# A change to a kernel

A Trainium2 kernel in Tile for eight cores. Each change is traced through the code before it is run; then its result is given, and at the end why.

## The reference

~~~python
import math
import jax, jax.numpy as jnp
from jax import lax
import numpy as np
D_MODEL = 1024
BATCH = 1
SEQ = 256
DEPTH = 1
CHUNK = 64
CONV_DIM = D_MODEL // 2
CONV_WIDTH = 3
ATTN_HEADS = 8
HEAD_DIM = 64
ATTN_DIM = ATTN_HEADS * HEAD_DIM
Q_BLOCK = 128
IN_SPLITS = (CONV_DIM, CONV_DIM, CONV_DIM, ATTN_DIM, ATTN_DIM, ATTN_DIM, ATTN_HEADS, D_MODEL, D_MODEL)
IN_COLS = sum(IN_SPLITS)
N_EXPERTS = 32
TOP_K = 4
D_FF = D_MODEL
SWIGLU_ALPHA = 1.702
SWIGLU_LIMIT = 7.0
ROUTE_BLOCK = 256
RMS_EPS = 1e-5
kernel_name = "hybrid_gated_conv_fox_moe_block"
def rmsnorm(x, g):
    xf = x.astype(jnp.float32)
    y = xf * lax.rsqrt(jnp.mean(xf * xf, axis=-1, keepdims=True) + RMS_EPS)
    return y.astype(x.dtype) * g
def split_cols(u):
    idx = np.cumsum(IN_SPLITS)[:-1].tolist()
    return jnp.split(u, idx, axis=-1)
def short_gated_conv(b_gate, c_gate, xc, conv_w):
    u = c_gate * xc
    S = u.shape[1]
    up = jnp.pad(u, ((0, 0), (CONV_WIDTH - 1, 0), (0, 0)))
    conv = sum(conv_w[j] * up[:, j:j + S] for j in range(CONV_WIDTH))
    return b_gate * conv
def forgetting_attention(q, k, v, logf):
    Bsz, S, H, Dh = q.shape
    nb = S // Q_BLOCK
    scale = 1.0 / math.sqrt(Dh)
    c = jnp.cumsum(logf, axis=1).transpose(0, 2, 1)
    kh = k.transpose(0, 2, 1, 3)
    vh = v.transpose(0, 2, 1, 3)
    qb = q.reshape(Bsz, nb, Q_BLOCK, H, Dh).transpose(1, 0, 3, 2, 4)
    cb = c.reshape(Bsz, H, nb, Q_BLOCK).transpose(2, 0, 1, 3)
    key_pos = jnp.arange(S)
    def block(args):
        qi, ci, i = args
        q_pos = i * Q_BLOCK + jnp.arange(Q_BLOCK)
        s = jnp.einsum('bhqd,bhkd->bhqk', qi, kh).astype(jnp.float32) * scale
        s = s + (ci[..., :, None] - c[:, :, None, :])
        s = jnp.where(key_pos[None, :] <= q_pos[:, None], s, -jnp.inf)
        p = jax.nn.softmax(s, axis=-1).astype(vh.dtype)
        return jnp.einsum('bhqk,bhkd->bhqd', p, vh)
    o = lax.map(block, (qb, cb, jnp.arange(nb)))
    return o.transpose(1, 0, 3, 2, 4).reshape(Bsz, S, H * Dh)
def moe_ffn(h, w_router, b_router, w_gate_up, b_gate_up, w_down, b_down):
    N, D = h.shape
    logits = (h @ w_router + b_router).astype(jnp.float32)
    top_val, top_idx = lax.top_k(logits, TOP_K)
    gates = jax.nn.softmax(top_val, axis=-1)
    M = N * TOP_K
    flat_e = top_idx.reshape(-1)
    flat_tok = (jnp.arange(M) // TOP_K).astype(jnp.int32)
    flat_w = gates.reshape(-1)
    order = jnp.argsort(flat_e, stable=True)
    sorted_e = flat_e[order]
    counts = jnp.bincount(flat_e, length=N_EXPERTS)
    padded = ((counts + ROUTE_BLOCK - 1) // ROUTE_BLOCK) * ROUTE_BLOCK
    start = jnp.cumsum(counts) - counts
    pend = jnp.cumsum(padded)
    pstart = pend - padded
    dest = pstart[sorted_e] + (jnp.arange(M) - start[sorted_e])
    n_blocks = -(-M // ROUTE_BLOCK) + N_EXPERTS
    P = n_blocks * ROUTE_BLOCK
    slot_tok = jnp.full((P,), N, jnp.int32).at[dest].set(flat_tok[order])
    slot_w = jnp.zeros((P,), h.dtype).at[dest].set(flat_w[order].astype(h.dtype))
    block_e = jnp.minimum(jnp.searchsorted(pend, jnp.arange(n_blocks) * ROUTE_BLOCK, side='right'), N_EXPERTS - 1)
    h_pad = jnp.concatenate([h, jnp.zeros((1, D), h.dtype)], axis=0)
    xs = h_pad[slot_tok].reshape(n_blocks, ROUTE_BLOCK, D)
    def expert_block(args):
        xb, e = args
        gu = xb @ w_gate_up[e] + b_gate_up[e]
        x_glu, x_lin = jnp.split(gu, 2, axis=-1)
        x_glu = jnp.minimum(x_glu, SWIGLU_LIMIT)
        x_lin = jnp.clip(x_lin, -SWIGLU_LIMIT, SWIGLU_LIMIT)
        act = (x_glu * jax.nn.sigmoid(SWIGLU_ALPHA * x_glu)) * (x_lin + 1.0)
        return act @ w_down[e] + b_down[e]
    ys = lax.map(expert_block, (xs, block_e)).reshape(P, D)
    out = jnp.zeros((N + 1, D), h.dtype).at[slot_tok].add(ys * slot_w[:, None])
    return out[:N]
def setup_float32(seed: int = 0) -> dict:
    key = jax.random.key(0)
    ks = jax.random.split(key, 16)
    f32 = jnp.float32
    nrm = lambda k, shp, s: jax.random.normal(k, shp, f32) * s
    return {
        "x": nrm(ks[0], (BATCH, SEQ, D_MODEL), 1.0),
        "g_mix": 1.0 + nrm(ks[1], (D_MODEL,), 0.02),
        "w_in": nrm(ks[2], (D_MODEL, IN_COLS), D_MODEL ** -0.5),
        "conv_w": nrm(ks[3], (CONV_WIDTH, CONV_DIM), CONV_WIDTH ** -0.5),
        "b_f": 3.0 + nrm(ks[4], (ATTN_HEADS,), 0.5),
        "w_conv_o": nrm(ks[5], (CONV_DIM, D_MODEL), CONV_DIM ** -0.5),
        "w_attn_o": nrm(ks[6], (ATTN_DIM, D_MODEL), ATTN_DIM ** -0.5),
        "w_out": nrm(ks[7], (D_MODEL, D_MODEL), D_MODEL ** -0.5),
        "g_ffn": 1.0 + nrm(ks[8], (D_MODEL,), 0.02),
        "w_router": nrm(ks[9], (D_MODEL, N_EXPERTS), D_MODEL ** -0.5),
        "b_router": nrm(ks[10], (N_EXPERTS,), 0.01),
        "w_gate_up": nrm(ks[11], (N_EXPERTS, D_MODEL, 2 * D_FF), D_MODEL ** -0.5),
        "b_gate_up": nrm(ks[12], (N_EXPERTS, 2 * D_FF), 0.01),
        "w_down": nrm(ks[13], (N_EXPERTS, D_FF, D_MODEL), D_FF ** -0.5),
        "b_down": nrm(ks[14], (N_EXPERTS, D_MODEL), 0.01),
        "g_final": 1.0 + nrm(ks[15], (D_MODEL,), 0.02),
    }
def reference_float32(x, g_mix, w_in, conv_w, b_f, w_conv_o, w_attn_o, w_out, g_ffn, w_router, b_router, w_gate_up, b_gate_up, w_down, b_down, g_final):
    Bsz, S, D = x.shape
    for _ in range(DEPTH):
        h = rmsnorm(x, g_mix)
        u = h @ w_in
        cb, cc, cx, q, k, v, fl, gc, ga = split_cols(u)
        y_conv = short_gated_conv(cb, cc, cx, conv_w) @ w_conv_o
        logf = jax.nn.log_sigmoid((fl + b_f).astype(jnp.float32))
        hs = (Bsz, S, ATTN_HEADS, HEAD_DIM)
        o = forgetting_attention(q.reshape(hs), k.reshape(hs), v.reshape(hs), logf)
        y_attn = o @ w_attn_o
        mixed = jax.nn.sigmoid(gc) * y_conv + jax.nn.sigmoid(ga) * y_attn
        x = x + mixed @ w_out
        h2 = rmsnorm(x, g_ffn).reshape(Bsz * S, D)
        x = x + moe_ffn(h2, w_router, b_router, w_gate_up, b_gate_up, w_down, b_down).reshape(Bsz, S, D)
    return rmsnorm(x, g_final)
_drawn_inputs = setup_float32
def setup_float32(seed=0):
    import zlib
    import numpy as np
    out = dict(_drawn_inputs(seed))
    spreads = {}
    factors = {'b_gate_up': 8.0, 'b_down': 8.0, 'g_final': 2.861}
    for name, (base, spread) in spreads.items():
        noise = np.random.default_rng([zlib.crc32(name.encode()), seed]).standard_normal(out[name].shape)
        drawn = base * np.exp(spread * noise) if base else spread * noise
        out[name] = __import__('jax').numpy.asarray(drawn.astype(out[name].dtype))
    for name, factor in factors.items():
        out[name] = (out[name] * factor).astype(out[name].dtype)
    return out
def setup_inputs():
    return {k: jnp.asarray(v).astype(jnp.bfloat16) for k, v in setup_float32(0).items()}
def reference(**inputs):
    out = reference_float32(**{k: v.astype(jnp.float32) for k, v in inputs.items()})
    return jax.tree.map(lambda v: v.astype(jnp.bfloat16), out)
~~~

## The kernel

This version passes the check below.

~~~python
import numpy as np
import ml_dtypes
import concourse.bass as bass
import concourse.tile as tile
from concourse import mybir
ALL = ("core_a", "core_b", "hbm")
F32 = mybir.dt.float32
BF = mybir.dt.bfloat16
U32 = mybir.dt.uint32
ALU = mybir.AluOpType
AF = mybir.ActivationFunctionType
AX = mybir.AxisListType
GROUPS = [list(range(8))]
D = 1024
S = 256
NE = 4
CAP = 64
BIG = 16384.0
def input_shard_spec():
    return {
        "conv_w": (None, ALL),
        "b_f": (ALL,),
        "w_conv_o": (None, ALL),
        "w_attn_o": (None, ALL),
        "w_out": (None, ALL),
        "w_router": (ALL, None),
        "w_gate_up": (ALL, None, None),
        "b_gate_up": (ALL, None),
        "w_down": (ALL, None, None),
        "b_down": (ALL, None),
    }
def _constants():
    p = np.arange(128)
    ident = np.eye(128, dtype=np.float32)
    mask = np.where(p[None, :] <= p[:, None], 0.0, -1e30)
    k = np.arange(256)
    nu = np.where(p[:, None] <= k[None, :], -1.0, 0.0)
    strict = np.where(p[:, None] < p[None, :], 1.0, 0.0)
    pp, tt, qq = (p % 64) // 4, (p // 2) % 2, p % 2
    perm = np.zeros((128, 256), np.float32)
    for h in range(2):
        perm[p, h * 128 + pp * 8 + tt * 4 + h * 2 + qq] = 1.0
    cbf = np.concatenate([ident, mask, nu, strict, perm], axis=1).astype(ml_dtypes.bfloat16)
    blk = np.where(p[:, None] // 4 == p[None, :] // 4, 1.0 / D, 0.0)
    tab = np.zeros((8, 128, 204), np.float32)
    for r in range(8):
        tab[r, :, 0:128] = blk
        tab[r, :, 128:192] = np.arange(CAP) - BIG
        tab[r, :, 192:196] = 4 * r + np.arange(4)
        oh = ident[:, 16 * r : 16 * r + 16].astype(ml_dtypes.bfloat16)
        tab[r, :, 196:204] = np.ascontiguousarray(oh).view(np.float32)
    return cbf, tab
def kernel(tc, ins, outs):
    nc = tc.nc
    out = outs[0][:, :, :]
    ins = {k: a[tuple(slice(None) for _ in a.shape)] for k, a in ins.items()}
    v, s, g, pe, sy = nc.vector, nc.scalar, nc.gpsimd, nc.tensor, nc.sync
    cbf_np, tab_np = _constants()
    cbf_d = nc.inline_tensor(cbf_np, name="cbf")
    tab_d = nc.inline_tensor(tab_np, name="tab")
    x = ins["x"][0]
    w_in = ins["w_in"]
    SP = mybir.EngineType.SP
    with (
        tc.sbuf_pool(name="c", bufs=1) as c,
        tc.sbuf_pool(name="w", bufs=27) as wp,
        tc.sbuf_pool(name="t", bufs=2) as tp,
        tc.psum_pool(name="ps", bufs=4) as ps,
    ):
        pid = sy.partition_id()
        pid_g = g.partition_id()
        def t1(shape, dt, name):
            return c.tile(shape, dt, name=name)
        x_sb = t1([128, 2, D], BF, "x_sb")
        cbf = t1([128, 896], BF, "cbf_sb")
        bf_sb = t1([128, 1], BF, "bf_sb")
        vecs = t1([24, 128], BF, "vecs")
        wm = t1([128, 8, 648], BF, "wm")
        woc = t1([128, 8, 128], BF, "woc")
        wo = t1([128, 8, 128], BF, "wo")
        xs = t1([128, 2, 128], BF, "xs")
        wr = t1([128, 32], BF, "wr")
        br = t1([128, 32], BF, "br")
        tab = t1([128, 204], F32, "tab")
        bgu = t1([64, 128], BF, "bgu")
        bd = t1([NE, D], BF, "bd")
        gfin = t1([128, 256], BF, "gfin")
        ones = t1([128, 128], BF, "ones")
        nh = t1([128, 2], F32, "nh")
        up = t1([128, 258], F32, "up")
        sel = t1([128, 1032], BF, "sel")
        v.memset(vecs[:], 0.0)
        s.dma_start(out=vecs[0:8, :], in_=ins["g_mix"].rearrange("(k p) -> k p", p=128))
        s.dma_start(out=vecs[8:16, :], in_=ins["g_ffn"].rearrange("(k p) -> k p", p=128))
        g.dma_start(out=vecs[18:21, 64:128], in_=ins["conv_w"])
        g.dma_start(out=bf_sb[:], in_=ins["b_f"].partition_broadcast(128))
        g.dma_start(out=vecs[16:17, :], in_=ins["g_ffn"].rearrange("(k p) -> k p", p=128)[bass.ds(pid_g, 1), :])
        v.memset(ones[:], 1.0)
        v.memset(nh[:], -0.5)
        v.memset(up[64:128, 0:2], 0.0)
        v.memset(sel[:], 0.0)
        w3 = w_in.rearrange("(k p) n -> p k n", p=128)
        def win(dst, n, src, mult):
            sy.dma_start(out=wm[:, :, dst : dst + n], in_=w3[:, :, bass.ds(pid * mult + src, n)])
        with tc.manual_schedule(engines={SP}):
            sy.dma_start(out=x_sb[:], in_=x.rearrange("(p t) d -> p t d", t=2))
            sy.dma_start(out=cbf[:], in_=cbf_d[:, :])
            win(640, 1, 3072, 1)
            win(576, 64, 2560, 64)
            win(0, 64, 1536, 64)
            win(64, 64, 512, 64)
            win(128, 64, 2048, 64)
            win(192, 64, 1024, 64)
            win(256, 64, 0, 64)
            win(320, 128, 3080, 128)
            win(448, 128, 4104, 128)
            sy.dma_start(out=woc[0:64], in_=ins["w_attn_o"].rearrange("(r p) n -> p r n", p=64))
            sy.dma_start(out=woc[64:128], in_=ins["w_conv_o"].rearrange("(r p) n -> p r n", p=64))
            sy.dma_start(out=wo[:], in_=ins["w_out"].rearrange("(k p) n -> p k n", p=128))
            sy.dma_start(
                out=xs[:], in_=x.rearrange("(p t) d -> p t d", t=2)[:, :, bass.ds(pid * 128, 128)]
            )
            sy.dma_start(out=wr[:], in_=ins["w_router"])
            hist = []
            def stream(shape, src):
                wt = wp.tile([128, 2048], BF, name="wt")
                n = shape[0] * shape[1]
                dst = wt[:, 0:n].rearrange("p (k n) -> p k n", k=shape[0])
                i = sy.dma_start(out=dst, in_=src.rearrange("(k p) n -> p k n", p=128))
                back = 3
                if len(hist) >= back:
                    tc.add_manual_dep(
                        i.ins,
                        hist[-back].ins.name,
                        mybir.DependencyInfo(mybir.DependencyClass.Sync, mybir.DependencyReason.DATA),
                        reason="few in flight",
                    )
                hist.append(i)
                return dst
            def load_gu(e):
                gu_t[e] = [stream((1, 2048), ins["w_gate_up"][e, k * 128 : (k + 1) * 128, :])[:, 0, :] for k in range(8)]
            def load_dn(e):
                row = {}
                if e < NE - 1:
                    for j in range(4):
                        d = stream((2, 1024), ins["w_down"][e, j * 256 : (j + 1) * 256, :])
                        for i in range(2):
                            for h in range(2):
                                row[2 * j + i, h] = d[:, i, h * 512 : h * 512 + 512]
                else:
                    for h in range(2):
                        for k0, n in ((0, 4), (4, 2), (6, 2)):
                            d = stream((n, 512), ins["w_down"][e, k0 * 128 : (k0 + n) * 128, h * 512 : h * 512 + 512])
                            for i in range(n):
                                row[k0 + i, h] = d[:, i, :]
                dn_t[e] = row
            gu_t, dn_t = {}, {}
            load_gu(0)
            for e in range(NE):
                if e + 1 < NE:
                    load_gu(e + 1)
                load_dn(e)
        g.dma_start(out=br[:], in_=ins["b_router"].partition_broadcast(128))
        g.dma_start(out=tab[:], in_=tab_d[:, :, :].rearrange("r p e -> p r e")[:, bass.ds(pid_g, 1), :].rearrange("p r e -> p (r e)"))
        g.dma_start(out=bgu[:], in_=ins["b_gate_up"].rearrange("e (m p) -> (e m) p", p=128))
        g.dma_start(out=bd[:], in_=ins["b_down"])
        g.dma_start(
            out=gfin[:],
            in_=ins["g_final"].rearrange("(q c) -> q c", q=4).unsqueeze(0).to_broadcast([32, 4, 256]),
        )
        ident = cbf[:, 0:128]
        mask = cbf[:, 128:256]
        nu = cbf[:, 256:512]
        strict = cbf[:, 512:640]
        perm = cbf[:, 640:896]
        blk = tab[:, 0:128]
        iotam = tab[:, 128:192]
        ids = tab[:, 192:196]
        oh16 = tab[:, 196:204].bitcast(BF)
        def psa(shape, dt=F32):
            return ps.tile(shape, dt, tag="a", name="psa")
        def psb(shape, dt=F32):
            return ps.tile(shape, dt, tag="b", name="psb")
        junk = t1([128, D], BF, "junk")
        junk2 = t1([128, D], BF, "junk2")
        ssq = t1([128, 2], F32, "ssq")
        s.activation(ssq[:], nh[:], AF.Exp)
        s.activation(junk[:], x_sb[:, 0, :], AF.Square, accum_out=ssq[:, 0:1])
        v.tensor_tensor_reduce(junk2[:], x_sb[:, 1, :], x_sb[:, 1, :], 1.0, 0.0, ALU.mult, ALU.add, ssq[:, 1:2])
        rs1 = t1([128, 2], F32, "rs1")
        v.tensor_scalar(rs1[:], ssq[:], 1.0 / D, 1e-5, ALU.mult, ALU.add)
        g.tensor_tensor(rs1[:], rs1[:], nh[:, 0:rs1.shape[1]], ALU.pow)
        xn = t1([128, 2, D], BF, "xn")
        for t in range(2):
            v.tensor_scalar(xn[:, t, :], x_sb[:, t, :], rs1[:, t : t + 1], None, ALU.mult)
        vtp = psa([128, 24], BF)
        pe.transpose(vtp[:], vecs[:], ident[0:24, 0:24])
        vT = t1([128, 24], F32, "vT")
        v.tensor_copy(vT[:], vtp[:])
        gmf = vT[:, 0:8]
        gff = vT[:, 8:16]
        gfsf = vT[:, 16:17]
        bff = t1([128, 1], F32, "bff")[:]
        v.tensor_copy(bff, bf_sb[:])
        cwf = vT[:, 18:21]
        hT = t1([128, 8, 256], BF, "hT")
        for k2 in range(2):
            tr = psb([128, 4, 256], BF)
            for kk in range(4):
                for t in range(2):
                    k = k2 * 4 + kk
                    pe.transpose(tr[:, kk, t * 128 : (t + 1) * 128], xn[:, t, k * 128 : (k + 1) * 128], ident)
            for kk in range(4):
                k = k2 * 4 + kk
                ho = hT[:, k, :].rearrange("q (p t) -> q t p", t=2)
                hi = tr[:, kk, :].rearrange("q (t p) -> q t p", t=2)
                if kk % 2 == 0:
                    v.tensor_scalar(ho, hi, gmf[:, k : k + 1], None, ALU.mult)
                else:
                    s.activation(ho, hi, AF.Copy, scale=gmf[:, k : k + 1])
        vf = psb([128, 2, 65])
        for t in range(2):
            for k in range(8):
                pe.matmul(vf[:, t, :], hT[:, k, t * 128 : (t + 1) * 128], wm[:, k, 576:641], start=(k == 0), stop=(k == 7))
        def proj(c0):
            o = psa([128, 256])
            for k in range(8):
                pe.matmul(o[:], wm[:, k, c0 : c0 + 128], hT[:, k, :], start=(k == 0), stop=(k == 7))
            return o
        z = t1([128, 2], F32, "z")
        v.tensor_scalar(z[:], vf[:, :, 64], bff, None, ALU.add)
        az = t1([128, 2], F32, "az")
        v.scalar_tensor_tensor(az[:], z[:], -1.0, z[:], ALU.mult, ALU.max)
        ez = t1([128, 2], F32, "ez")
        s.activation(ez[:], az[:], AF.Exp, scale=-1.0)
        lz = t1([128, 2], F32, "lz")
        s.activation(lz[:], ez[:], AF.Ln, bias=1.0)
        lf = t1([128, 2], F32, "lf")
        v.scalar_tensor_tensor(lf[:], z[:], 0.0, lz[:], ALU.min, ALU.subtract)
        lf4 = t1([128, 4], BF, "lf4")
        v.tensor_copy(lf4[:, 0:2], lf[:])
        v.tensor_tensor(lf4[:, 2:4], lf[:], lf4[:, 0:2], ALU.subtract)
        lfb = t1([128, 4, 128], BF, "lfb")
        v.tensor_copy(lfb[:], lf4[:].unsqueeze(2).to_broadcast([128, 4, 128]))
        vsb = t1([128, 2, 64], BF, "vsb")
        v.tensor_copy(vsb[:], vf[:, :, 0:64])
        qcc = proj(0)
        kcx = proj(128)
        xcb = proj(192)
        qT = t1([64, 256], BF, "qT")
        kT = t1([64, 256], BF, "kT")
        s.activation(qT[:], qcc[0:64, :], AF.Copy, scale=0.125)
        s.activation(kT[:], kcx[0:64, :], AF.Copy)
        ccs = t1([128, 256], F32, "ccs")
        s.activation(ccs[64:128, :], qcc[64:128, :], AF.Copy)
        v.tensor_tensor(up[64:128, 2:258], ccs[64:128, :], kcx[64:128, :], ALU.mult)
        a0 = t1([128, 256], F32, "a0")
        a1 = t1([128, 256], F32, "a1")
        snd1 = t1([128, 256], BF, "snd1")
        v.tensor_scalar(a0[64:128, :], up[64:128, 0:256], cwf[64:128, 0:1], None, ALU.mult)
        v.scalar_tensor_tensor(a1[64:128, :], up[64:128, 1:257], cwf[64:128, 1:2], a0[64:128, :], ALU.mult, ALU.add)
        v.scalar_tensor_tensor(a0[64:128, :], up[64:128, 2:258], cwf[64:128, 2:3], a1[64:128, :], ALU.mult, ALU.add)
        v.tensor_tensor(snd1[64:128, :], a0[64:128, :], xcb[64:128, :], ALU.mult)
        pT0 = psb([128, 2, 128], BF)
        pT1 = psb([128, 128], BF)
        pn = []
        for qt in range(2):
            nk = 128 * (qt + 1)
            sc = psb([128, nk])
            pe.matmul(sc[:], qT[:, qt * 128 : qt * 128 + 128], kT[:, 0:nk], start=True, stop=False)
            for hl in range(2):
                pe.matmul(sc[:], lfb[:, 2 * hl, :], nu[:, 0:nk], start=False, stop=False)
                if qt == 1:
                    pe.matmul(sc[:, 128:256], lfb[:, 2 * hl + 1, :], nu[:, 0:128], start=False, stop=False)
            pe.matmul(sc[:, nk - 128 : nk], ident, mask, start=False, stop=True)
            nm = t1([128, 1], F32, f"nm{qt}")
            v.reduce_max(nm[:], sc[:], axis=AX.X, negate=True)
            pr = t1([128, nk], BF, f"pr{qt}")
            sm = t1([128, 1], F32, f"sm{qt}")
            s.activation(pr[:], sc[:], AF.Exp, bias=nm[:], accum_out=sm[:])
            v.reciprocal(sm[:], sm[:])
            pnq = t1([128, nk], BF, f"pn{qt}")
            v.tensor_scalar(pnq[:], pr[:], sm[:], None, ALU.mult)
            pn.append(pnq)
            pe.transpose(pT0[:, qt, :], pnq[:, 0:128], ident)
            if qt == 1:
                pe.transpose(pT1[:], pnq[:, 128:256], ident)
        pt0 = t1([128, 256], BF, "pt0")
        pt1 = t1([128, 128], BF, "pt1")
        v.tensor_copy(pt0[:], pT0[:].rearrange("p a b -> p (a b)"))
        s.activation(pt1[:], pT1[:], AF.Copy)
        oT = psb([64, 256])
        pe.matmul(oT[:], vsb[:, 0, :], pt0[:], start=True, stop=False)
        pe.matmul(oT[:, 128:256], vsb[:, 1, :], pt1[:], start=False, stop=True)
        v.tensor_copy(snd1[0:64, :], oT[:])
        def gather8(send, recv, pat, mode):
            with tc.collective(replica_groups=GROUPS, shared_outs=[recv], sems=1) as cc:
                (sem,) = cc.sems
                inc = cc.remote_dma_broadcast_einops(recv, send, remote_sem=sem, **{mode: pat})
                cc.wait_inc(sem, inc, acquire=[recv])
        rc1 = t1([128, 8, 256], BF, "rc1")
        gather8(snd1[:], rc1[:], "R p f -> S p R f", "repeat")
        gcp = proj(320)
        gap = proj(448)
        tg = t1([128, 2, 256], F32, "tg")
        s.activation(tg[:, 0, :], gcp[:], AF.Tanh, scale=0.5)
        s.activation(tg[:, 1, :], gap[:], AF.Tanh, scale=0.5)
        v.tensor_scalar(tg[:], tg[:], 0.5, 0.5, ALU.mult, ALU.add)
        yc = psa([128, 256])
        ya = psa([128, 256])
        for r in range(8):
            pe.matmul(ya[:], woc[0:64, r, :], rc1[0:64, r, :], start=(r == 0), stop=(r == 7))
        for r in range(8):
            pe.matmul(yc[:], woc[64:128, r, :], rc1[64:128, r, :], start=(r == 0), stop=(r == 7))
        m0 = t1([128, 256], F32, "m0")
        m1 = t1([128, 256], F32, "m1")
        snd2 = t1([128, 256], BF, "snd2")
        v.tensor_tensor(m1[:], tg[:, 1, :], ya[:], ALU.mult)
        v.tensor_tensor(m0[:], tg[:, 0, :], yc[:], ALU.mult)
        v.tensor_tensor(
            snd2[:].rearrange("q (t p) -> q p t", t=2),
            m0[:].rearrange("q (p t) -> q p t", t=2),
            m1[:].rearrange("q (p t) -> q p t", t=2),
            ALU.add,
        )
        rc2 = t1([128, 8, 256], BF, "rc2")
        gather8(snd2[:], rc2[:], "R p f -> S p R f", "repeat")
        x2T = psa([128, 256])
        for t in range(2):
            pe.matmul(x2T[:, t * 128 : t * 128 + 128], xs[:, t, :], ident, start=(t == 0), stop=False)
        for r in range(8):
            pe.matmul(x2T[:], wo[:, r, :], rc2[:, r, :], start=False, stop=(r == 7))
        x2 = psa([128, 2, 128])
        pe.matmul(x2[:], ident, xs[:], start=True, stop=False)
        for r in range(8):
            for t in range(2):
                pe.matmul(x2[:, t, :], rc2[:, r, t * 128 : t * 128 + 128], wo[:, r, :], start=False, stop=(r == 7 and t == 1))
        xf = t1([128, 256], F32, "xf")
        v.tensor_scalar(xf[:], x2T[:], gfsf, None, ALU.mult)
        xhi = t1([128, 256], BF, "xhi")
        v.tensor_copy(xhi[:], xf[:])
        xlo = t1([128, 256], BF, "xlo")
        v.tensor_tensor(xlo[:], xf[:], xhi[:], ALU.subtract)
        snd3 = t1([128, 194], F32, "snd3")
        snd3b = snd3[:].bitcast(BF)
        lgp = psb([128, 2, 32])
        for t in range(2):
            pe.matmul(lgp[:, t, :], xhi[:, t * 128 : t * 128 + 128], wr[:], start=True, stop=False)
            pe.matmul(lgp[:, t, :], xlo[:, t * 128 : t * 128 + 128], wr[:], start=False, stop=True)
        for t in range(2):
            s.activation(junk[:, 0:128], x2[:, t, :], AF.Square, accum_out=snd3[:, 192 + t : 193 + t])
        s.activation(snd3b[:, 0:256], x2[:].rearrange("p a b -> p (a b)"), AF.Copy)
        v.tensor_copy(snd3[:, 128:192], lgp[:].rearrange("p a b -> p (a b)"))
        rc3 = t1([128, 8, 194], F32, "rc3")
        gather8(snd3[:], rc3[:], "R p f -> S p R f", "repeat")
        xg = rc3[:].rearrange("p r f -> p (r f)").bitcast(BF).rearrange("p (r f) -> p r f", r=8)
        lg = t1([128, 66], F32, "lg")
        v.tensor_reduce(lg[:], rc3[:, :, 128:194].rearrange("p r f -> p f r"), AX.X, ALU.add)
        rst = t1([128, 2], F32, "rst")
        v.tensor_scalar(rst[:], lg[:, 64:66], 1.0 / D, 1e-5, ALU.mult, ALU.add)
        g.tensor_tensor(rst[:], rst[:], nh[:, 0:rst.shape[1]], ALU.pow)
        brf = t1([128, 32], F32, "brf")
        v.tensor_copy(brf[:], br[:])
        logit = t1([128, 2, 32], F32, "logit")
        v8 = t1([128, 2, 8], F32, "v8")
        i8 = t1([128, 2, 8], U32, "i8")
        for t in range(2):
            v.scalar_tensor_tensor(logit[:, t, :], lg[:, t * 32 : t * 32 + 32], rst[:, t : t + 1], brf[:], ALU.mult, ALU.add)
            v.max(v8[:, t, :], logit[:, t, :])
            v.max_index(i8[:, t, :], v8[:, t, :], logit[:, t, :])
        i4 = t1([128, 2, 4], F32, "i4")
        v.tensor_copy(i4[:], i8[:, :, 0:4])
        eq = t1([128, 2, NE, 4], F32, "eq")
        for t in range(2):
            v.tensor_tensor(
                eq[:, t],
                i4[:, t, :].unsqueeze(1).to_broadcast([128, NE, 4]),
                ids.unsqueeze(2).to_broadcast([128, NE, 4]),
                ALU.is_equal,
            )
        mk = t1([128, 2, NE], F32, "mk")
        v.tensor_reduce(mk[:], eq[:], AX.X, ALU.add)
        mkb = t1([128, 2, NE], BF, "mkb")
        v.tensor_copy(mkb[:], mk[:])
        pos = psb([128, 2, NE])
        pe.matmul(pos[:, 0, :], strict, mkb[:, 0, :], start=True, stop=True)
        pe.matmul(pos[:, 1, :], ones[:], mkb[:, 0, :], start=True, stop=False)
        pe.matmul(pos[:, 1, :], strict, mkb[:, 1, :], start=False, stop=True)
        posm = t1([128, 2, NE], F32, "posm")
        v.scalar_tensor_tensor(posm[:], mk[:], -BIG, pos[:], ALU.mult, ALU.add)
        og = t1([128, 2, NE, CAP], BF, "og")
        for t in range(2):
            for e in range(NE):
                v.tensor_scalar(og[:, t, e, :], iotam, posm[:, t, e : e + 1], rst[:, t : t + 1], ALU.is_equal, ALU.mult)
        xe = hT
        for k2 in range(4):
            gp = psa([128, 2, NE * CAP])
            for kk in range(2):
                k = 2 * k2 + kk
                for t in range(2):
                    pe.matmul(
                        gp[:, kk, :],
                        xg[:, k, t * 128 : t * 128 + 128],
                        og[:, t].rearrange("p e j -> p (e j)"),
                        start=(t == 0),
                        stop=(t == 1),
                    )
            for kk in range(2):
                k = 2 * k2 + kk
                if kk == 0:
                    v.tensor_scalar(xe[:, k, :], gp[:, kk, :], gff[:, k : k + 1], None, ALU.mult)
                else:
                    s.activation(xe[:, k, :], gp[:, kk, :], AF.Copy, scale=gff[:, k : k + 1])
        nv = t1([128, 2], F32, "nv")
        v.tensor_scalar(nv[:], v8[:, :, 0], -1.0, None, ALU.mult)
        e4 = t1([128, 2, 4], F32, "e4")
        es = t1([128, 2], F32, "es")
        for t in range(2):
            s.activation(e4[:, t, :], v8[:, t, 0:4], AF.Exp, bias=nv[:, t : t + 1], accum_out=es[:, t : t + 1])
        v.reciprocal(es[:], es[:])
        gt = t1([128, 2, NE], F32, "gt")
        gte = t1([128, 2, NE, 4], F32, "gte")
        for t in range(2):
            v.scalar_tensor_tensor(
                gte[:, t],
                eq[:, t],
                es[:, t : t + 1],
                e4[:, t, :].unsqueeze(1).to_broadcast([128, NE, 4]),
                ALU.mult,
                ALU.mult,
            )
        v.tensor_reduce(gt[:], gte[:], AX.X, ALU.add)
        gtb = t1([128, 2, NE], BF, "gtb")
        v.tensor_copy(gtb[:], gt[:])
        gth = t1([128, 2, NE], F32, "gth")
        v.tensor_scalar(gth[:], gt[:], 0.5, None, ALU.mult)
        pg = t1([128, 2, NE, CAP], BF, "pg")
        for t in range(2):
            for e in range(NE):
                v.tensor_scalar(pg[:, t, e, :], iotam, posm[:, t, e : e + 1], gth[:, t, e : e + 1], ALU.is_equal, ALU.mult)
        gTp = psa([NE, 2, 128], BF)
        for t in range(2):
            pe.transpose(gTp[:, t, :], gtb[:, t, :], ident)
        gT = t1([NE, 2, 128], BF, "gT")
        s.activation(gT[:], gTp[:], AF.Copy)
        sT = t1([128, 2, 2, 128], BF, "sT")
        sTp = psa([128, 2, 2, 128], BF)
        for e2 in range(2):
            for t in range(2):
                pe.transpose(sTp[:, e2, t, :], pg[:, t, 2 * e2 : 2 * e2 + 2, :].rearrange("p e j -> p (e j)"), ident)
        s.activation(sT[:], sTp[:], AF.Copy)
        comb = [[psb([128, 512]) for h in range(2)] for t in range(2)]
        for t in range(2):
            for h in range(2):
                pe.matmul(comb[t][h][:], gT[:, t, :], bd[:, h * 512 : h * 512 + 512], start=True, stop=False, skip_group_check=True)
        def gate_up(e):
            pg_ = psa([128, 8, CAP])
            pu_ = psa([128, 8, CAP])
            for h, o in ((0, pg_), (1, pu_)):
                pe.matmul(
                    o[:],
                    bgu[:],
                    ident[0:64, e * 16 + h * 8 : e * 16 + h * 8 + 8].unsqueeze(2).to_broadcast([64, 8, CAP]),
                    start=True,
                    stop=False,
                    skip_group_check=True,
                )
            for k in range(8):
                for h, o in ((0, pg_), (1, pu_)):
                    for m in range(8):
                        pe.matmul(
                            o[:, m, :],
                            gu_t[e][k][:, h * 1024 + m * 128 : h * 1024 + m * 128 + 128],
                            xe[:, k, e * CAP : (e + 1) * CAP],
                            start=False,
                            stop=(k == 7 and m == 7),
                            skip_group_check=True,
                        )
            gg = tp.tile([128, 8, CAP], F32, name="gg")
            th = tp.tile([128, 8, CAP], F32, name="th")
            uu = tp.tile([128, 8, CAP], F32, name="uu")
            act = tp.tile([128, 8, CAP], BF, name="act")
            v.tensor_scalar(gg[:], pg_[:], 7.0, None, ALU.min)
            s.activation(th[:], gg[:], AF.Tanh, scale=0.851)
            v.tensor_scalar(uu[:], pu_[:], 7.0, -7.0, ALU.min, ALU.max)
            v.scalar_tensor_tensor(uu[:], uu[:], 1.0, gg[:], ALU.add, ALU.mult)
            v.scalar_tensor_tensor(act[:], th[:], 1.0, uu[:], ALU.add, ALU.mult)
            return act
        ys = {}
        def down(e, act, h):
            if (e // 2, h) not in ys:
                ys[e // 2, h] = tp.tile([128, 512], BF, name=f"y{h}")
            y = ys[e // 2, h]
            r = slice((e % 2) * 64, (e % 2) * 64 + 64)
            yp = psa([128, 512])
            for k in range(8):
                pe.matmul(yp[r, :], act[:, k, :], dn_t[e][k, h], start=(k == 0), stop=(k == 7))
            if h == 0:
                v.tensor_copy(y[r, :], yp[r, :])
            else:
                s.activation(y[r, :], yp[r, :], AF.Copy)
        def combine(e2, h):
            for t in range(2):
                pe.matmul(comb[t][h][:], sT[:, e2, t, :], ys[e2, h][:], start=False, stop=(e2 == 1), skip_group_check=True)
        snd4 = x_sb[:].rearrange("p h (g c) -> p (h g) c", g=4)
        rc4 = [xn[0:64].rearrange("p t (q c) -> p (t q) c", q=4), rc2[0:64]]
        def send_half(h):
            for t in range(2):
                dst = snd4[:, h * 4 + t * 2 : h * 4 + t * 2 + 2, :].rearrange("p a b -> p (a b)")
                if t == 0:
                    v.tensor_copy(dst, comb[t][h][:])
                else:
                    s.activation(dst, comb[t][h][:], AF.Copy)
            gather8(snd4[:, h * 4 : h * 4 + 4, :], rc4[h], "R (S p) g c -> S (p g) R c", "rearrange")
        def fold(h):
            for r in range(8):
                pe.matmul(
                    red[:], perm[0:64, h * 128 : h * 128 + 128], rc4[h][:, r, :], start=False, stop=(h == 1 and r == 7), skip_group_check=True
                )
        v.tensor_copy(
            sel[:].rearrange("p (g x) -> p g x", x=129)[:, :, 0:128:8], oh16.unsqueeze(1).to_broadcast([128, 8, 16])
        )
        with tc.manual_schedule(engines={mybir.EngineType.PE}):
            act = {0: gate_up(0)}
            act[1] = gate_up(1)
            for h in range(2):
                down(0, act[0], h)
            act[2] = gate_up(2)
            for h in range(2):
                down(1, act[1], h)
            act[3] = gate_up(3)
            for h in range(2):
                combine(0, h)
            for h in range(2):
                down(2, act[2], h)
            red = psa([128, 256])
            for gi in range(8):
                t, q = gi // 4, gi % 4
                pe.matmul(
                    red[:].rearrange("p (r c) -> p r c", r=2),
                    sel[:, gi * 128 : gi * 128 + 128],
                    xg[:, 2 * q : 2 * q + 2, t * 128 : t * 128 + 128],
                    start=(gi == 0),
                    stop=False,
                    skip_group_check=True,
                )
            down(3, act[3], 0)
            combine(1, 0)
            send_half(0)
            down(3, act[3], 1)
            combine(1, 1)
            send_half(1)
            fold(0)
            fold(1)
        fs = t1([128, 1], F32, "fs")
        s.activation(junk[:, 0:256], red[:], AF.Square, accum_out=fs[:])
        rp = psa([128, 1])
        pe.matmul(rp[:], blk, fs[:], start=True, stop=True)
        rf = t1([128, 1], F32, "rf")
        v.tensor_scalar(rf[:], rp[:], 1e-5, None, ALU.add)
        g.tensor_tensor(rf[:], rf[:], nh[:, 0:rf.shape[1]], ALU.pow)
        snd5 = t1([128, 256], BF, "snd5")
        v.scalar_tensor_tensor(snd5[:], red[:], rf[:], gfin[:], ALU.mult, ALU.mult)
        rc5 = rc1
        gather8(snd5[:], rc5[:], "R p f -> S p R f", "repeat")
        sy.dma_start(out=out[0].rearrange("(s p t) (q c) -> (p t q) s c", t=2, s=8, q=4), in_=rc5[:])
~~~

## The check

Each version is built for the chip and then run in the instruction-level simulator with its race detector on. The run must end, and the outputs must be finite and agree with the reference within bounds. A version can fail by a data race, a semaphore race, a deadlock, NaN or inf, wrong values, a read of memory that it has not written, or a refusal by the build. The simulator fills memory that was never written with NaN and refuses most reads of bytes that still belong to an earlier tile. Tile gives a tile its slot at its first write; tiles of one tag take their slots in the order in which the code first writes them, while other ready work may be reordered; a deadlock over slots is found when the kernel is built. The race detector takes semaphore waits and drains, with what follows from them, as order. Queue order serves between TensorE's matmuls and transposes, except in the row-tile case below; on another engine it does not order a compute instruction's write after an earlier compute instruction's read, whatever the distance. It also counts as data races, when nothing orders them, two engines on one PSUM bank and 32-partition quadrant, reads included; two matmuls from different row tiles of one tiling mode into one bank and quadrant; and two Pool instructions in which different Q7 cores both read or both write the same 16 partitions, the cores being counted from each operand's start partition. A wait on an engine's compute instruction covers its earlier compute instructions. Most reads of SBUF or PSUM bytes last written under another tensor's name are refused, padding included.

## Change 1, to the kernel above

~~~diff
--- before.py
+++ after.py
@@ -15,7 +15,6 @@
 S = 256
 NE = 4
 CAP = 64
-BIG = 16384.0
 def input_shard_spec():
     return {
         "conv_w": (None, ALL),
@@ -40,15 +39,15 @@
     perm = np.zeros((128, 256), np.float32)
     for h in range(2):
         perm[p, h * 128 + pp * 8 + tt * 4 + h * 2 + qq] = 1.0
-    cbf = np.concatenate([ident, mask, nu, strict, perm], axis=1).astype(ml_dtypes.bfloat16)
+    iota = np.broadcast_to(np.arange(1.0, CAP + 1), (128, CAP))
+    cbf = np.concatenate([ident, mask, nu, strict, perm, iota], axis=1).astype(ml_dtypes.bfloat16)
     blk = np.where(p[:, None] // 4 == p[None, :] // 4, 1.0 / D, 0.0)
-    tab = np.zeros((8, 128, 204), np.float32)
+    tab = np.zeros((8, 128, 140), np.float32)
     for r in range(8):
         tab[r, :, 0:128] = blk
-        tab[r, :, 128:192] = np.arange(CAP) - BIG
-        tab[r, :, 192:196] = 4 * r + np.arange(4)
+        tab[r, :, 128:132] = 4 * r + np.arange(4)
         oh = ident[:, 16 * r : 16 * r + 16].astype(ml_dtypes.bfloat16)
-        tab[r, :, 196:204] = np.ascontiguousarray(oh).view(np.float32)
+        tab[r, :, 132:140] = np.ascontiguousarray(oh).view(np.float32)
     return cbf, tab
 def kernel(tc, ins, outs):
     nc = tc.nc
@@ -72,7 +71,7 @@
         def t1(shape, dt, name):
             return c.tile(shape, dt, name=name)
         x_sb = t1([128, 2, D], BF, "x_sb")
-        cbf = t1([128, 896], BF, "cbf_sb")
+        cbf = t1([128, 960], BF, "cbf_sb")
         bf_sb = t1([128, 1], BF, "bf_sb")
         vecs = t1([24, 128], BF, "vecs")
         wm = t1([128, 8, 648], BF, "wm")
@@ -81,7 +80,7 @@
         xs = t1([128, 2, 128], BF, "xs")
         wr = t1([128, 32], BF, "wr")
         br = t1([128, 32], BF, "br")
-        tab = t1([128, 204], F32, "tab")
+        tab = t1([128, 140], F32, "tab")
         bgu = t1([64, 128], BF, "bgu")
         bd = t1([NE, D], BF, "bd")
         gfin = t1([128, 256], BF, "gfin")
@@ -173,10 +172,10 @@
         nu = cbf[:, 256:512]
         strict = cbf[:, 512:640]
         perm = cbf[:, 640:896]
+        iota = cbf[:, 896:960]
         blk = tab[:, 0:128]
-        iotam = tab[:, 128:192]
-        ids = tab[:, 192:196]
-        oh16 = tab[:, 196:204].bitcast(BF)
+        ids = tab[:, 128:132]
+        oh16 = tab[:, 132:140].bitcast(BF)
         def psa(shape, dt=F32):
             return ps.tile(shape, dt, tag="a", name="psa")
         def psb(shape, dt=F32):
@@ -354,6 +353,11 @@
         rc3 = t1([128, 8, 194], F32, "rc3")
         gather8(snd3[:], rc3[:], "R p f -> S p R f", "repeat")
         xg = rc3[:].rearrange("p r f -> p (r f)").bitcast(BF).rearrange("p (r f) -> p r f", r=8)
+        rc2w = rc2[:].rearrange("p r f -> p (r f)")
+        rc3w = rc3[:].rearrange("p r f -> p (r f)").bitcast(BF)
+        warm = psb([128, 512])
+        for i in range(18):
+            pe.matmul(warm[:], ident, (rc2w if i < 6 else rc3w)[:, 0:512], start=True, stop=True)
         lg = t1([128, 66], F32, "lg")
         v.tensor_reduce(lg[:], rc3[:, :, 128:194].rearrange("p r f -> p f r"), AX.X, ALU.add)
         rst = t1([128, 2], F32, "rst")
@@ -386,12 +390,18 @@
         pe.matmul(pos[:, 0, :], strict, mkb[:, 0, :], start=True, stop=True)
         pe.matmul(pos[:, 1, :], ones[:], mkb[:, 0, :], start=True, stop=False)
         pe.matmul(pos[:, 1, :], strict, mkb[:, 1, :], start=False, stop=True)
-        posm = t1([128, 2, NE], F32, "posm")
-        v.scalar_tensor_tensor(posm[:], mk[:], -BIG, pos[:], ALU.mult, ALU.add)
+        posm = t1([128, 2, NE], BF, "posm")
+        v.scalar_tensor_tensor(posm[:], pos[:], 1.0, mk[:], ALU.add, ALU.mult)
+        hit = t1([128, 2, NE, CAP], BF, "hit")
         og = t1([128, 2, NE, CAP], BF, "og")
         for t in range(2):
-            for e in range(NE):
-                v.tensor_scalar(og[:, t, e, :], iotam, posm[:, t, e : e + 1], rst[:, t : t + 1], ALU.is_equal, ALU.mult)
+            v.tensor_tensor(
+                hit[:, t],
+                iota.unsqueeze(1).to_broadcast([128, NE, CAP]),
+                posm[:, t, :].unsqueeze(2).to_broadcast([128, NE, CAP]),
+                ALU.is_equal,
+            )
+            v.tensor_scalar(og[:, t], hit[:, t], rst[:, t : t + 1], None, ALU.mult)
         xe = hT
         for k2 in range(4):
             gp = psa([128, 2, NE * CAP])
@@ -411,49 +421,7 @@
                     v.tensor_scalar(xe[:, k, :], gp[:, kk, :], gff[:, k : k + 1], None, ALU.mult)
                 else:
                     s.activation(xe[:, k, :], gp[:, kk, :], AF.Copy, scale=gff[:, k : k + 1])
-        nv = t1([128, 2], F32, "nv")
-        v.tensor_scalar(nv[:], v8[:, :, 0], -1.0, None, ALU.mult)
-        e4 = t1([128, 2, 4], F32, "e4")
-        es = t1([128, 2], F32, "es")
-        for t in range(2):
-            s.activation(e4[:, t, :], v8[:, t, 0:4], AF.Exp, bias=nv[:, t : t + 1], accum_out=es[:, t : t + 1])
-        v.reciprocal(es[:], es[:])
-        gt = t1([128, 2, NE], F32, "gt")
-        gte = t1([128, 2, NE, 4], F32, "gte")
-        for t in range(2):
-            v.scalar_tensor_tensor(
-                gte[:, t],
-                eq[:, t],
-                es[:, t : t + 1],
-                e4[:, t, :].unsqueeze(1).to_broadcast([128, NE, 4]),
-                ALU.mult,
-                ALU.mult,
-            )
-        v.tensor_reduce(gt[:], gte[:], AX.X, ALU.add)
-        gtb = t1([128, 2, NE], BF, "gtb")
-        v.tensor_copy(gtb[:], gt[:])
-        gth = t1([128, 2, NE], F32, "gth")
-        v.tensor_scalar(gth[:], gt[:], 0.5, None, ALU.mult)
-        pg = t1([128, 2, NE, CAP], BF, "pg")
-        for t in range(2):
-            for e in range(NE):
-                v.tensor_scalar(pg[:, t, e, :], iotam, posm[:, t, e : e + 1], gth[:, t, e : e + 1], ALU.is_equal, ALU.mult)
-        gTp = psa([NE, 2, 128], BF)
-        for t in range(2):
-            pe.transpose(gTp[:, t, :], gtb[:, t, :], ident)
-        gT = t1([NE, 2, 128], BF, "gT")
-        s.activation(gT[:], gTp[:], AF.Copy)
-        sT = t1([128, 2, 2, 128], BF, "sT")
-        sTp = psa([128, 2, 2, 128], BF)
-        for e2 in range(2):
-            for t in range(2):
-                pe.transpose(sTp[:, e2, t, :], pg[:, t, 2 * e2 : 2 * e2 + 2, :].rearrange("p e j -> p (e j)"), ident)
-        s.activation(sT[:], sTp[:], AF.Copy)
-        comb = [[psb([128, 512]) for h in range(2)] for t in range(2)]
-        for t in range(2):
-            for h in range(2):
-                pe.matmul(comb[t][h][:], gT[:, t, :], bd[:, h * 512 : h * 512 + 512], start=True, stop=False, skip_group_check=True)
-        def gate_up(e):
+        def gate_up_mm(e):
             pg_ = psa([128, 8, CAP])
             pu_ = psa([128, 8, CAP])
             for h, o in ((0, pg_), (1, pu_)):
@@ -476,6 +444,9 @@
                             stop=(k == 7 and m == 7),
                             skip_group_check=True,
                         )
+            return pg_, pu_
+        def swiglu(pre):
+            pg_, pu_ = pre
             gg = tp.tile([128, 8, CAP], F32, name="gg")
             th = tp.tile([128, 8, CAP], F32, name="th")
             uu = tp.tile([128, 8, CAP], F32, name="uu")
@@ -486,19 +457,21 @@
             v.scalar_tensor_tensor(uu[:], uu[:], 1.0, gg[:], ALU.add, ALU.mult)
             v.scalar_tensor_tensor(act[:], th[:], 1.0, uu[:], ALU.add, ALU.mult)
             return act
+        def gate_up(e):
+            return swiglu(gate_up_mm(e))
         ys = {}
-        def down(e, act, h):
+        def down(e, act, h, mid=None):
             if (e // 2, h) not in ys:
                 ys[e // 2, h] = tp.tile([128, 512], BF, name=f"y{h}")
             y = ys[e // 2, h]
             r = slice((e % 2) * 64, (e % 2) * 64 + 64)
             yp = psa([128, 512])
             for k in range(8):
+                if k == 5 and mid is not None:
+                    mid()
                 pe.matmul(yp[r, :], act[:, k, :], dn_t[e][k, h], start=(k == 0), stop=(k == 7))
-            if h == 0:
-                v.tensor_copy(y[r, :], yp[r, :])
-            else:
-                s.activation(y[r, :], yp[r, :], AF.Copy)
+            v.tensor_copy(y[r, 0:224], yp[r, 0:224])
+            s.activation(y[r, 224:512], yp[r, 224:512], AF.Copy)
         def combine(e2, h):
             for t in range(2):
                 pe.matmul(comb[t][h][:], sT[:, e2, t, :], ys[e2, h][:], start=False, stop=(e2 == 1), skip_group_check=True)
@@ -507,10 +480,8 @@
         def send_half(h):
             for t in range(2):
                 dst = snd4[:, h * 4 + t * 2 : h * 4 + t * 2 + 2, :].rearrange("p a b -> p (a b)")
-                if t == 0:
-                    v.tensor_copy(dst, comb[t][h][:])
-                else:
-                    s.activation(dst, comb[t][h][:], AF.Copy)
+                v.tensor_copy(dst[:, 0:224], comb[t][h][:, 0:224])
+                s.activation(dst[:, 224:512], comb[t][h][:, 224:512], AF.Copy)
             gather8(snd4[:, h * 4 : h * 4 + 4, :], rc4[h], "R (S p) g c -> S (p g) R c", "rearrange")
         def fold(h):
             for r in range(8):
@@ -520,8 +491,50 @@
         v.tensor_copy(
             sel[:].rearrange("p (g x) -> p g x", x=129)[:, :, 0:128:8], oh16.unsqueeze(1).to_broadcast([128, 8, 16])
         )
-        with tc.manual_schedule(engines={mybir.EngineType.PE}):
-            act = {0: gate_up(0)}
+        with tc.manual_schedule(engines={mybir.EngineType.PE, mybir.EngineType.DVE}):
+            pre = gate_up_mm(0)
+            nv = t1([128, 2], F32, "nv")
+            v.tensor_scalar(nv[:], v8[:, :, 0], -1.0, None, ALU.mult)
+            e4 = t1([128, 2, 4], F32, "e4")
+            es = t1([128, 2], F32, "es")
+            for t in range(2):
+                s.activation(e4[:, t, :], v8[:, t, 0:4], AF.Exp, bias=nv[:, t : t + 1], accum_out=es[:, t : t + 1])
+            v.reciprocal(es[:], es[:])
+            gt = t1([128, 2, NE], F32, "gt")
+            gte = t1([128, 2, NE, 4], F32, "gte")
+            for t in range(2):
+                v.scalar_tensor_tensor(
+                    gte[:, t],
+                    eq[:, t],
+                    es[:, t : t + 1],
+                    e4[:, t, :].unsqueeze(1).to_broadcast([128, NE, 4]),
+                    ALU.mult,
+                    ALU.mult,
+                )
+            v.tensor_reduce(gt[:], gte[:], AX.X, ALU.add)
+            gtb = t1([128, 2, NE], BF, "gtb")
+            v.tensor_copy(gtb[:], gt[:])
+            gth = t1([128, 2, NE], F32, "gth")
+            v.tensor_scalar(gth[:], gt[:], 0.5, None, ALU.mult)
+            pg = t1([128, 2, NE, CAP], BF, "pg")
+            for t in range(2):
+                v.tensor_tensor(pg[:, t], hit[:, t], gth[:, t, :].unsqueeze(2).to_broadcast([128, NE, CAP]), ALU.mult)
+            gTp = psa([NE, 2, 128], BF)
+            for t in range(2):
+                pe.transpose(gTp[:, t, :], gtb[:, t, :], ident)
+            gT = t1([NE, 2, 128], BF, "gT")
+            s.activation(gT[:], gTp[:], AF.Copy)
+            sT = t1([128, 2, 2, 128], BF, "sT")
+            sTp = psa([128, 2, 2, 128], BF)
+            for e2 in range(2):
+                for t in range(2):
+                    pe.transpose(sTp[:, e2, t, :], pg[:, t, 2 * e2 : 2 * e2 + 2, :].rearrange("p e j -> p (e j)"), ident)
+            s.activation(sT[:], sTp[:], AF.Copy)
+            comb = [[psb([128, 512]) for h in range(2)] for t in range(2)]
+            for t in range(2):
+                for h in range(2):
+                    pe.matmul(comb[t][h][:], gT[:, t, :], bd[:, h * 512 : h * 512 + 512], start=True, stop=False, skip_group_check=True)
+            act = {0: swiglu(pre)}
             act[1] = gate_up(1)
             for h in range(2):
                 down(0, act[0], h)
@@ -545,9 +558,10 @@
                     skip_group_check=True,
                 )
             down(3, act[3], 0)
-            combine(1, 0)
-            send_half(0)
-            down(3, act[3], 1)
+            def first_half():
+                combine(1, 0)
+                send_half(0)
+            down(3, act[3], 1, first_half)
             combine(1, 1)
             send_half(1)
             fold(0)
~~~

### Trace

1. Hunks in order.
 - `BIG` goes. `iota` 1..64 joins `cbf` (896 to 960 columns). `tab` shrinks to 140, so `ids` is 128:132 and `oh16` 132:140.
 - After `rc3`, a tile `warm` (PSUM tag b) and 18 matmuls read `rc2w` and `rc3w` columns 0:512.
 - `posm` becomes bf16 and is computed as (pos+1)*mk. A new `hit` mask feeds `og`.
 - The gate-weight block moves behind `gate_up_mm(0)`. `gate_up` is split into matmuls and `swiglu`.
 - `down` gets a `mid` callback. Evacuations are split at column 224 between VectorE and ScalarE, and so are those in `send_half`.
 - The manual schedule now covers DVE as well as PE.
 - `combine(1, 0)` and `send_half(0)` run inside `down(3, act[3], 1, ...)`.

2. Constants. The old parts are 128+128+256+128+256 = 896, and 64 more make 960. This equals the `cbf` tile and `iota = cbf[:, 896:960]`. For `tab`, 128+4+8 = 140, and `oh16` is 8 fp32 = 16 bf16, as its broadcast to [128, 8, 16] needs. `cbf` is filled whole by `sy.dma_start(out=cbf[:], in_=cbf_d[:, :])`, so the iota bytes are written before use. `iotam` has no reader left.

3. Slot mask. Is bf16 exact for `posm`? `pos` is a count of earlier tokens: at most 127 for t=0 and 255 for t=1. Plus one gives at most 256, and integers up to 256 are exact in bf16. Unselected tokens give 0, which no entry of 1..64 equals. A selected token of rank j gives j+1, which matches column j, as before. Ranks from 64 up match nothing, also as before. `v.scalar_tensor_tensor(posm[:], pos[:], 1.0, mk[:], ...)` has one PSUM tensor input, which is allowed. `og` is still mask times `rst`, and `pg` is mask times `gth`, so the values hold.

4. The `warm` matmuls, i < 6. `rc2w` is `rc2` as [128, 2048] bf16, and columns 0:512 are cores 0 and 1's `snd2`, written by the second gather. The contents are finite. The output is 512 fp32 = 2048 bytes, exactly one bank. Each matmul has `start=True`, so none accumulates.

5. The `warm` matmuls, i = 6..17. `rc3` is [128, 8, 194] fp32, so a core's row is 388 bf16 columns. `snd3b[:, 0:256]` is bf16 data (128 fp32 words). Words 128:192 are logits written as fp32 by `v.tensor_copy(snd3[:, 128:192], lgp[:]...)`, and words 192:194 are fp32 sums of squares. Columns 0:512 of `rc3w` therefore cover:
 - 0:256, bf16 data of r=0;
 - 256:388, the 66 fp32 words of r=0 seen as 132 bf16 halves;
 - 388:512, the first 124 bf16 values of r=1.
 All bytes are written, so this is no read of unwritten memory.

6. What do the 132 halves hold when read as bf16? The high half of an fp32 logit is a sensible bf16. The low half is the lower 16 mantissa bits, read as sign, 8 exponent bits and 7 mantissa bits. The logits are fp32 sums over 128 products for `xhi` and 128 for `xlo`, so their low mantissa bits are practically arbitrary. Exponent 255 then occurs about once in 256. There are 64 logits on each of 128 partitions, 8192 low halves, so about 32 patterns of Inf or NaN are expected. The chance of none is about e^-32.

7. What do they do? `pe.matmul(warm[:], ident, ...)` computes ident.T @ rhs. A NaN in a moving column gives NaN in that column for all 128 outputs, and an Inf gives 0 * Inf = NaN off its own row. So some of PSUM columns 256:388 become NaN on every core. No instruction reads `warm` afterwards, and the next tenant of its bank starts afresh with a `start=True` matmul (`pos` and `comb` all have one), so the final output does not get these values. They do arise on the way, in a real operand and a real result of a TensorE instruction, and the check's E class names values on the way.

8. Does `warm` block a slot? Tag b has four slots. `tr`, `vf`, `pT0`, `pT1`, `sc`, `oT` and `lgp` are done or releasable once read. `warm` is released after its last matmul, and `pos` after `posm`. The four `comb` tiles then take all four slots, and nothing later uses tag b.

9. Reads of `rc2` by `warm` against the later gather into `rc4[1] = rc2[0:64]`: the read is traced before the collective whose `shared_outs` names those bytes. The collective's own handshake lies outside the printed lines, but the `x2T` matmuls' reads of `rc2` rest on the same one.

10. Tag a under the PE and DVE order. `pre` holds two slots, `gTp` and `sTp` the other two. `swiglu(pre)` stands before `gate_up(1)` in DVE order and its inputs are `pre` alone, so the first two slots free. On DVE, `nv` to `pg` depend on `v8`, `eq`, `hit` and ScalarE's `e4`, none of which waits for later PE work. PE's transposes wait for `gtb` and `pg`, both already ahead in the DVE queue. `sT` and `gT` leave on ScalarE. No cycle appears.

11. `down(3, act[3], 1, first_half)`: k = 0..4 write `yp[64:128]`, then `combine(1, 0)` writes `comb[t][0]`, then k = 5..7 finish. `yp` is its own bank, so neither start flag clears the other's bits. `combine(1, 0)` needs `ys[1, 0]`, whose last copies were issued in `down(3, act[3], 0)`. DVE runs the `send_half(0)` copies before the h=1 evacuation; they wait only on `combine`, ahead in PE order. `red` and the two `yp` tiles need three of the four a slots.

12. Evacuation split. `yp[r, 0:224]` on VectorE and `yp[r, 224:512]` on ScalarE touch one bank and quadrant. Could that be a PSUM collision? Both access the same tile, and Tile serialises two engines on one bank within a tensor. The `comb` split closes likewise. The column ranges join at 224 without a gap, in `y` and in `snd4`.

13. Space: `hit` adds 1024 bytes per partition, `cbf` 128, `tab` drops 256, `posm` shrinks. The growth is under 1 KiB, beside weights of 27 * 4096 = 110592 bytes and about 90 KB of others, some 10 KB below 208 KiB.

14. Weighing. Routing, slots, evacuation and ordering hold up. The one fault is the `rc3w` window of 512 columns over fp32 words 128:194 of the first row, which makes NaN in `warm` on practically any data. It is met at the first `rc3` warm matmul. The doubt is only whether NaN in a discarded PSUM tile is counted. The forecast is that NaN on the way is reported.

Verdict before the run: it produces NaN or inf (chance of passing: 22 in 100).

### Result

The version produced NaN or inf.

~~~text
concourse.bass_interp.WorkerFailure: Worker process crashed during simulation: 1 (exit code 1), 3 (exit code 1), 4 (exit code 1), 6 (exit code 1), 7 (exit code 1), 8 (exit code 1)
Worker 1 raised bass_rust.NonfiniteError: rc3_525 has 34 nan elements, 0.0518798828125%
(The other workers' errors are in this exception's `raised`, and on stderr.)
~~~

## Trying a fix

Steps 5 to 7 found this fault: `rc3_525` is the moving operand `rc3w[:, 0:512]`, and 34 of its 128 * 512 elements, 0.0518798828125%, are NaN on worker 1. The repair must give the `warm` matmuls only bf16 payload, keeping 512 columns.

~~~diff
--- before.py
+++ after.py
@@ -354,9 +354,7 @@
         gather8(snd3[:], rc3[:], "R p f -> S p R f", "repeat")
         xg = rc3[:].rearrange("p r f -> p (r f)").bitcast(BF).rearrange("p (r f) -> p r f", r=8)
-        rc2w = rc2[:].rearrange("p r f -> p (r f)")
-        rc3w = rc3[:].rearrange("p r f -> p (r f)").bitcast(BF)
-        warm = psb([128, 512])
+        warm = psb([128, 2, 256])
         for i in range(18):
-            pe.matmul(warm[:], ident, (rc2w if i < 6 else rc3w)[:, 0:512], start=True, stop=True)
+            pe.matmul(warm[:], ident, (rc2 if i < 6 else xg)[:, 0:2, 0:256], start=True, stop=True)
         lg = t1([128, 66], F32, "lg")
         v.tensor_reduce(lg[:], rc3[:, :, 128:194].rearrange("p r f -> p f r"), AX.X, ALU.add)
~~~

`xg[:, 0:2, 0:256]` covers only the bf16 payload of two cores and skips the 132 halves after each. The output stays at 512 fp32 in one bank, with 18 matmuls and no new tile; `red` already reads `xg` in this two-row form. The remaining risk is a fault in the later schedule of VectorE and TensorE, or in the split evacuations, that the first stop hid. Steps 8 to 12 speak against one. Chance of passing: 87 in 100.

The patched version passed the check.

The run confirms the cure in the simulator: the `warm` matmuls now read only bytes written as bf16, and the check passes; the patched version was not run on a chip. All 18 matmuls and their 512 columns stay, no order is added and no part of the change is given up. No other printed matmul reads the fp32 words of `rc3` as bf16. The schedule and the split evacuations passed together; no run tested them alone.

## Why change 1 failed

The rule that decides the case is that no NaN may stand in an operand that a matmul (not a transpose) reads, even where its result is thrown away. It comes from the message.

Before the change, TensorE reached `rc3` only through `xg` at columns 0:256 of a row, and the sums and logits were read as fp32 by `v.tensor_reduce`.

On a chip only the checker objects: `warm` is never read, its NaN stays in its own bank, and a later tenant's first matmul has `start=True`, which by the Trainium skill's PSUM page overwrites instead of adding.

The trace in hindsight. The forecast before the change's run was right, by the right cause; steps 5 to 7 decided it. Step 7's "E class" stands nowhere in the printed check; that values on the way are tested is shown only by the message. Step 6 counted only the logits, 8192 low halves and about 32 patterns; with the sums of squares it is 8448 and about 33. Step 13's estimates are off: the printed tiles other than `wt` come to about 95 to 96 KB, not 90, which leaves some 6 to 7 KB below 208 KiB, not 10; its conclusion that they fit stands. Step 9 rested on a handshake outside the printed lines. Step 14's doubt, whether NaN in a discarded PSUM tile counts, is not settled: the operand was refused first. The patched version keeps the changes that steps 8 to 13 closed, which supports them in the simulator.

To carry over. When an added matmul, even one whose result is thrown away, reads a bitcast view of a tile with mixed dtypes, count the columns of each field in a row and check that the window covers only bytes written in the dtype it is read as, or bytes that cannot form a NaN or an Inf in that dtype.
